# A change to a kernel

A Trainium2 kernel in Tile. Each change is traced through the code before it is run; then its result is given, and at the end why.

## The inputs

From the reference program:

~~~python
D_MODEL = 1024
BATCH = 1
SEQ = 512
DEPTH = 2
GRID_W = 64
CTX_LEN = 256
NA_HEADS = 8
HEAD_DIM = 64
NA_WIDTH = NA_HEADS * HEAD_DIM
WIN_H = 8
WIN_W = 16
SG_GROUPS = 4
SG_CHUNK = 128
SG_WIDTH = 512
D_FF = 2816
ROPE_THETA = 10000.0
EPS = 1e-6
N_MOD = 9
Q0, K0, V0 = 0, NA_WIDTH, 2 * NA_WIDTH
U0 = 3 * NA_WIDTH
VS0 = U0 + SG_WIDTH
G0 = VS0 + SG_WIDTH
IN_COLS = G0 + 2 * D_MODEL
kernel_name = "hybrid_na_gmlp_macaron_dit"
_drawn_inputs = setup_inputs
def setup_inputs(seed: int = 0) -> dict:
    key = jax.random.key(seed)
    ks = jax.random.split(key, 24)
    f32 = jnp.float32
    nrm = lambda k, shape, s: jax.random.normal(k, shape, f32) * s
    D, L = D_MODEL, DEPTH
    return {
        "x": nrm(ks[0], (BATCH, SEQ, D), 1.0),
        "c": nrm(ks[1], (BATCH, D), 1.0),
        "ctx": nrm(ks[2], (BATCH, CTX_LEN, D), 1.0),
        "c_ctx": nrm(ks[3], (D,), 1.0),
        "w_ada": nrm(ks[4], (L, D, N_MOD * D), 0.5 * D ** -0.5),
        "b_ada": nrm(ks[5], (L, N_MOD * D), 0.02),
        "norm_g": 1.0 + nrm(ks[6], (L, 3, D), 0.02),
        "w_ff1_up": nrm(ks[7], (L, D, 2 * D_FF), D ** -0.5),
        "w_ff1_down": nrm(ks[8], (L, D_FF, D), D_FF ** -0.5),
        "w_in": nrm(ks[9], (L, D, IN_COLS), D ** -0.5),
        "b_gate": nrm(ks[10], (L, 2 * D), 0.02),
        "rpb": nrm(ks[11], (L, NA_HEADS, 2 * WIN_H - 1, 2 * WIN_W - 1), 0.1),
        "ln_v_g": 1.0 + nrm(ks[12], (L, SG_WIDTH), 0.02),
        "ln_v_b": nrm(ks[13], (L, SG_WIDTH), 0.02),
        "w_s": nrm(ks[14], (L, SG_GROUPS, SG_CHUNK, SG_CHUNK), 0.5 * SG_CHUNK ** -0.5),
        "b_s": 1.0 + nrm(ks[15], (L, SG_GROUPS, SG_CHUNK), 0.02),
        "w_pa": nrm(ks[16], (L, NA_WIDTH, D), NA_WIDTH ** -0.5),
        "w_pb": nrm(ks[17], (L, SG_WIDTH, D), SG_WIDTH ** -0.5),
        "w_o": nrm(ks[18], (L, D, D), D ** -0.5),
        "w_ff2_up": nrm(ks[19], (L, D, 2 * D_FF), D ** -0.5),
        "w_ff2_down": nrm(ks[20], (L, D_FF, D), D_FF ** -0.5),
        "final_g": 1.0 + nrm(ks[21], (D,), 0.02),
    }
def setup_inputs(seed=0):
    import zlib
    import numpy as np
    out = dict(_drawn_inputs(seed))
    spreads = {}
    factors = {'ctx': 2.846,
     'norm_g': 7.295,
     'b_gate': 8.0,
     'rpb': 34.573,
     'ln_v_g': 31.945,
     'ln_v_b': 29.703,
     'b_s': 8.0,
     'final_g': 7.608}
    for name, (base, spread) in spreads.items():
        noise = np.random.default_rng([zlib.crc32(name.encode()), seed]).standard_normal(out[name].shape)
        drawn = base * np.exp(spread * noise) if base else spread * noise
        out[name] = __import__('jax').numpy.asarray(drawn.astype(out[name].dtype))
    for name, factor in factors.items():
        out[name] = (out[name] * factor).astype(out[name].dtype)
    return out
~~~

## The kernel

This version passes the check below. Parts that the changes do not touch are left out, as marked.

~~~python
import numpy as np
import concourse.bacc as bacc
import concourse.bass as bass
import concourse.tile as tile
from concourse import mybir
from concourse.bass_utils import run_bass_kernel_spmd
F32 = mybir.dt.float32
F32R = mybir.dt.float32r
AF = mybir.ActivationFunctionType
ALU = mybir.AluOpType
P = 128
D = 1024
KD = D // P
DEPTH = 2
NX = 512
NC = 256
T = NX + NC
GRID_W = 64
ROWS = NX // GRID_W
HEADS = 8
HD = 64
WIN_W = 16
F = 2816
NF = F // P
EPS = 1e-6
N_MOD = 9
MAINS = ((0, 4), (4, 4), (8, 4), (12, 4), (16, 4))
LAST = (20, 2)
H = T // 2
KQ = KD // 2
QUARTERS = ("a11", "a12", "s2", "s1", "s3", "s4", "a22")
ON_POOL = ("s1", "a22")
O_LAST = 3
MASKED = -1e30
BIG = 3e38
ROT = 8
EVERY = (2, 3)
LAG_T = 2
LEAD = 3
FIRST = (2, 1, 2)
UP_EVERY = 2
DOWN_EVERY = 2
EXTRAS = (0.85, 0.65, 0.85, 0)
MIX_EXTRAS = (1, 0.5)
QUIET = 5
START_EXTRAS = 1.6
STANDARD = (5, 3)
HOLD = 5
WAITS_END = (1, 2, 3)
AT_END = 5
HOLD_END = 4
LAG_W = 4
WAITS = ((1, 2, 3), (3, 2, 2))
CTX = (NX, NC)
HALVES = ((0, 256), (256, 256))
LAT = (0, NX)
BOTH = (CTX, LAT)
C_ADA = 0
C_NORM = DEPTH * N_MOD * KD
C_GATE = C_NORM + DEPTH * 3 * KD
C_FIN = C_GATE + DEPTH * 16
C_LNG = C_FIN + KD
C_LNB = C_LNG + DEPTH * 4
C_ALL = C_LNB + DEPTH * 4
def row_at(i):
    return 2 * (i % 4) + i // 4
def token_order():
    t2 = np.arange(NX)
    col = (t2 // ROWS - ROT) % GRID_W
    lat = row_at(t2 % ROWS) * GRID_W + col
    i = np.arange(P)
    chunk = (i % 2) * GRID_W + (i // 2 - ROT) % GRID_W
    ctx = np.concatenate([n * P + chunk for n in range(NC // P)])
    return lat, ctx, chunk
def rope_tables():
    lat, _, _ = token_order()
    n_freq = HD // 4
    freqs = (np.float32(10000.0) ** (-np.arange(n_freq, dtype=np.float32) / np.float32(n_freq))).astype(np.float32)
    rows = (lat // GRID_W).astype(np.float32)
    cols = (lat % GRID_W).astype(np.float32)
    ang = np.concatenate([rows[None, :] * freqs[:, None], cols[None, :] * freqs[:, None]], 0).astype(np.float32)
    a64 = ang.astype(np.float64)
    return np.stack(
        [np.tile(np.cos(a64).astype(np.float32), (4, 1)), np.tile(np.sin(a64).astype(np.float32), (4, 1))], 1
    )
def bias_layout(rpb):
    ci, r = np.divmod(np.arange(P), ROWS)
    jj, rk = np.divmod(np.arange(256), ROWS)
    dr = row_at(rk)[None, :] - row_at(r)[:, None] + ROWS - 1
    dc = jj[None, :] - ci[:, None] + ROT - 1
    mid = (jj[None, :] >= ci[:, None]) & (jj[None, :] < ci[:, None] + WIN_W)
    fix = ((jj >= ROT) & (jj < ROT + WIN_W))[None, :]
    kinds = (mid, np.where(ci[:, None] < ROT, fix, mid), np.where(ci[:, None] > ROT, fix, mid))
    out = np.empty((HEADS, P, 3, 256), np.float32)
    for k, ok in enumerate(kinds):
        g = rpb[:, dr, np.clip(dc, 0, 2 * WIN_W - 2)]
        g = np.where(ok[None], g, np.float32(MASKED))
        if k == 2:
            g = np.concatenate([g[..., 128:], g[..., :128]], -1)
        out[:, :, k] = g
    return out.reshape(HEADS, P, 768)
def cols_units(w, order=None):
    k, n = w.shape
    return w.reshape(k // P, P, n // P, P).transpose(2, 1, 0, 3).reshape(n // P, P, k)
def close_units(w):
    n = w.shape[0] // P
    return w.reshape(n, P, KD, P).transpose(2, 0, 1, 3).reshape(n, KD, P, P).transpose(0, 2, 1, 3).reshape(n, P, D)
def half_units(w):
    return w.reshape(2, 4, P, 2, 256).transpose(3, 0, 2, 1, 4).reshape(4, P, 1024)
def layout(inp):
    a = {k: np.asarray(v) for k, v in inp.items()}
    lat, ctx, chunk = token_order()
    d = {}
    xt = np.concatenate([a["x"][0][lat], a["ctx"][0][ctx]], 0).T
    d["xt"] = xt.reshape(KD, P, T)
    cond = np.stack([a["c"][0], a["c_ctx"]], -1)
    d["cond"] = cond.reshape(KD, P, 2).transpose(1, 0, 2)
    d["condb"] = np.broadcast_to(cond.T.reshape(2, 1, D), (2, P, D))
    d["ada"] = a["w_ada"].reshape(DEPTH, D, N_MOD, KD, P).transpose(0, 2, 3, 4, 1).reshape(-1, P, D)[2 * KD:]
    d["first"] = a["w_ada"][0][:, :2 * D].reshape(KD, P, 2, KD, P).transpose(3, 1, 0, 2, 4).reshape(KD, P, 2048)
    cols = [
        a["b_ada"].reshape(-1, P), a["norm_g"].reshape(-1, P), a["b_gate"].reshape(-1, P), a["final_g"].reshape(-1, P),
        a["ln_v_g"].reshape(-1, P), a["ln_v_b"].reshape(-1, P),
    ]
    d["cols"] = np.concatenate(cols, 0).T
    up, dm, dl, win, pab, om, ol = [], [], [], [], [], [], []
    e_cols = np.arange(HEADS)[:, None] * HD + 2 * np.arange(32)[None, :]
    qk = np.concatenate([np.concatenate([e_cols[g:g + 4].ravel(), e_cols[g:g + 4].ravel() + 1]) for g in (0, 4)])
    for l in range(DEPTH):
        for n in ("1", "2"):
            u = cols_units(a[f"w_ff{n}_up"][l])
            up.append(np.stack([u[:NF], u[NF:]], 1).reshape(2 * NF, P, D))
            w = a[f"w_ff{n}_down"][l]
            dm.append([cols_units(w[f * P:(f + m) * P]) for f, m in MAINS])
            dl.append(close_units(w[LAST[0] * P:]))
        w = a["w_in"][l]
        q = cols_units(w[:, :512][:, qk])
        k = cols_units(w[:, 512:1024][:, qk])
        win.append(np.concatenate([
            q, k, half_units(w[:, 1024:1536]), cols_units(w[:, 1536:2560]),
            cols_units(w[:, 2560:]),
        ], 0))
        pab.append(np.concatenate([cols_units(a["w_pa"][l]), cols_units(a["w_pb"][l])], 2))
        om.append(cols_units(a["w_o"][l][:(KD - O_LAST) * P]))
        ol.append(close_units(a["w_o"][l][(KD - O_LAST) * P:]))
    d["up"] = np.concatenate(up, 0)
    for p in range(len(MAINS)):
        d[f"dm{p}"] = np.concatenate([m[p] for m in dm], 0)
    d["dl"] = np.concatenate(dl, 0)
    d["win"] = np.concatenate(win, 0)
    d["pab"] = np.concatenate(pab, 0)
    d["om"] = np.concatenate(om, 0)
    d["ol"] = np.concatenate(ol, 0)
    d["bt"] = np.concatenate([bias_layout(a["rpb"][l]) for l in range(DEPTH)], 0)
    ws = a["w_s"][:, :, chunk][:, :, :, chunk]
    d["ws"] = ws.transpose(0, 3, 1, 2).reshape(DEPTH, P, 512)
    row = lambda v: np.broadcast_to(v.reshape(DEPTH, 1, 512), (DEPTH, P, 512))
    d["bs"] = row(a["b_s"][:, :, chunk])
    d["rope"] = rope_tables().reshape(P, 1024)
    pick = np.zeros((P, 2), np.float32)
    for c in range(2):
        pick[c::32, c] = 1
    d["eye"] = np.concatenate([np.eye(P, dtype=np.float32), pick], 1)
    return {k: np.ascontiguousarray(v) for k, v in d.items()}
class Unit:
    __slots__ = ("src", "n", "split", "raw", "hi", "lo", "eng")
    def __init__(self, src, n, split=True, eng="gpsimd"):
        self.src, self.n, self.split, self.eng = src, n, split, eng
        self.raw = self.hi = self.lo = None
    def loads(self):
        return 1
    def steps(self):
        return (None,) if self.split else ()
    def tiles(self):
        return 1 if self.n <= 512 else 2
class Pair:
    __slots__ = ("src", "raw", "q", "s3", "begun")
    def __init__(self, src):
        self.src, self.raw, self.q, self.s3, self.begun = src, [], {}, None, False
    def loads(self):
        return 2
    def steps(self):
        return QUARTERS
class Stream:
    def __init__(self, nc, pool, region, yielding, units, n_raw, n_w):
        self.nc, self.pool, self.region, self.yielding, self.units = nc, pool, region, yielding, units
        self.n_raw, self.n_w, self.room = n_raw, n_w, n_raw - 1
        self.load_of = [(u, i) for u in units for i in range(u.loads())]
        self.step_of = [(u, name) for u in units for name in u.steps()]
        self.at = {id(u): i for i, u in enumerate(units)}
# ... lines 191 to 197 left out
    def tile(self):
        return self.pool.tile([P, 1024], F32R, tag="wq", bufs=self.n_w, name="wq")
    def split(self, src, hi, lo, eng):
        self.nc.scalar.copy(out=hi, in_=src)
        eng.tensor_tensor(out=lo, in0=src, in1=hi.bitcast(F32), op=ALU.subtract)
    def quarter(self, u, name):
# ... lines 204 to 212 left out
        w = u.q[name] = self.tile()
# ... lines 214 to 230 left out
    def sum(self, out, x, y, op):
        self.nc.vector.tensor_tensor(out=out, in0=x, in1=y, op=op)
    def begin(self, u):
        if not u.begun:
            u.begun = True
            a, b = (t[:, :512] for t in u.raw)
            u.s3 = self.region("F").tile([P, 512], F32, tag="s3", name="s3")
            self.sum(u.s3, a, b, ALU.subtract)
            self.sum(b, b, u.raw[1][:, 512:], ALU.add)
    def next_step(self):
# ... lines 241 to 243 left out
        need = 1 if name else u.tiles()
        if self.loaded < self.first_load[id(u)] + u.loads() or self.w_live + need > self.n_w:
            return False
        if name:
            self.quarter(u, name)
        else:
            t = [self.tile() for _ in range(need)]
# ... lines 251 to 257 left out
    def next_load(self):
        if self.loaded == len(self.load_of) or self.raw_live >= self.room:
            return False
        u, i = self.load_of[self.loaded]
        raw = self.pool.tile([P, 1024], F32, tag="wraw", bufs=self.n_raw, name="wraw")
# ... lines 263 to 271 left out
    def advance(self, most=1):
        while True:
            moved = most > 0 and self.next_step()
            most -= moved
            if not (self.next_load() or moved):
                return
    def until(self, u, name):
        at = self.last_step[id(u), name]
        self.advance(max(0, at + 1 - self.done))
        while self.done <= at and self.yielding():
            self.advance(at + 1 - self.done)
        assert self.done > at, "weights not resident"
    def take(self, units):
        for u in units:
            assert u is self.units[self.used], "weights out of order"
            self.used += 1
            if isinstance(u, Unit):
                if u.split:
                    self.until(u, None)
                else:
                    self.advance(0)
                    assert u.raw is not None, "weights not resident"
    def drop(self, units):
        for u in units:
            if u.split:
                u.hi = u.lo = None
                self.w_live -= u.tiles()
            else:
                u.raw = None
                self.raw_live -= 1
        self.advance(0)
    def drop_quarter(self, u, name):
        u.q[name] = None
        self.w_live -= 1
class Core:
    def __init__(self, nc, tc, pools, A):
        self.nc, self.tc, self.A = nc, tc, A
        self.const, self.wts, self.big, self.tmp, self.psum, self.dram = pools
# ... lines 310 to 320 left out
    def t3(self, name, dt=F32):
        return self.big.tile([P, T], dt, tag="t3", bufs=self.n_t3, name=name)
    def ps(self, name="ps"):
        return self.psum.tile([P, 512], F32, tag="ps", bufs=8, name=name)
    def sm(self, n, name, bufs=4):
        return self.tmp.tile([P, n], F32, tag=name, bufs=bufs, name=name)
    def region(self, name):
        if name != self.region_of:
            if self.pool is not None:
                self.bt = self.rope = self.wsx = self.off = None
                self.pool[0].__exit__(None, None, None)
            self.pool = None
            if name:
                cm = self.tc.tile_pool(name=name, bufs=1, reuse_waits="tile")
                self.pool = (cm, cm.__enter__())
            self.region_of = name
        return self.pool and self.pool[1]
    def task(self, units, gen, own=False):
        self.tasks.append((units, gen, own))
    def background(self, gen):
        self.side.append(gen)
    def step(self):
        if self.tail:
            do = self.tail.pop(0)
            do and do()
        for side in (self.side2, self.side, self.side3):
            self.advance(side)
    @staticmethod
    def advance(side):
        if side:
            try:
                next(side[0])
            except StopIteration:
                side.pop(0)
    def modulate(self):
        left = bool(self.side3)
        self.advance(self.side3)
        return left
    def drain(self):
        while self.side or self.side2:
            self.step()
    def run(self):
        units = [u for us, _, _ in self.tasks for u in us]
        self.stream = Stream(self.nc, self.wts, self.region, self.modulate, units, self.n_raw, self.n_w)
        for us, gen, own in self.tasks:
            if own:
                us = []
            else:
                self.stream.take(us)
            for n in gen() or ():
                for _ in range(1 if n is None else n):
                    self.step()
# ... lines 373 to 376 left out
    def mm3(self, out, groups, w, xs, first, last):
        nc = self.nc
        wh, wl = w
        xh, xl = xs
        for g, (o, n) in enumerate(groups):
            nc.tensor.matmul(out[g][:, :n], lhsT=wh, rhs=xh[:, o:o + n], start=first, stop=False)
            nc.tensor.matmul(out[g][:, :n], lhsT=wh, rhs=xl[:, o:o + n], start=False, stop=False)
        for g, (o, n) in enumerate(groups):
            nc.tensor.matmul(out[g][:, :n], lhsT=wl, rhs=xh[:, o:o + n], start=False, stop=last)
    def block(self, out, groups, unit, ks, xs, every=4):
        n = len(ks)
        for i in range(n):
            w = (unit.hi[:, ks[i]:ks[i] + P], unit.lo[:, ks[i]:ks[i] + P])
            self.mm3(out, groups, w, xs[i], i == 0, i == n - 1)
            if (i + 1) % every == 0 and i + 1 < n:
                yield
    def setup(self):
        nc, A, const = self.nc, self.A, self.const
        self.cond = const.tile([P, 16], F32, name="cond")
        nc.scalar.dma_start(out=self.cond, in_=A["cond"].rearrange("p k c -> p (k c)"))
        eye = const.tile([P, P + 2], F32, name="eye")
        nc.scalar.dma_start(out=eye, in_=A["eye"])
        self.eye, self.sel2 = eye[:, :P], eye[:, P:]
        self.cols = const.tile([P, C_ALL], F32, name="cols")
        nc.scalar.dma_start(out=self.cols, in_=A["cols"])
        self.ones = const.tile([P, P], F32, name="ones")
        nc.vector.memset(self.ones, 1.0)
        self.silu_c = const.tile([P, 16], F32, name="silu_c")
# ... lines 405 to 411 left out
        self.scale1 = const.tile([P, KD], F32, name="scale1")
# ... lines 413 to 420 left out
        self.mods = [const.tile([P, N_MOD, 2, KD], F32, name=f"mods{l}") for l in range(DEPTH)]
        self.xs = self.dram.tile([KD, P, T], F32, name="xs")
        self.half_gate = const.tile([P, DEPTH * 16], F32, name="half_gate")
    def setup_late(self):
        nc = self.nc
        nc.vector.tensor_scalar(
            out=self.half_gate, in0=self.cols[:, C_GATE:C_GATE + DEPTH * 16], scalar1=0.5, scalar2=None, op0=ALU.mult
        )
    def tables(self):
        nc = self.nc
        pool = self.region("A")
        self.bt = [pool.tile([P, 1024], F32, tag=f"bt{i}", name="bt") for i in range(2)]
        self.rope = pool.tile([P, 1024], F32, name="rope")
        nc.sync.dma_start(out=self.rope, in_=self.A["rope"])
        for bt in self.bt:
            nc.gpsimd.memset(bt[:, 768:], 0.0)
    def conditions(self):
        self.condb = [self.const.tile([P, 1024], F32, name=f"condb{c}") for c in range(2)]
        self.products = self.const.tile([P, 1024], mybir.dt.bfloat16, name="products")
        for c in range(2):
            self.nc.sync.dma_start(out=self.condb[c], in_=self.A["condb"][c])
    def silu_conditions(self):
        for c in range(2):
            self.nc.scalar.activation(out=self.condb[c], in_=self.condb[c], func=AF.Silu)
# ... lines 445 to 461 left out
        def start(d, unit):
            self.stream.take([unit])
            self.side3.append(part(d, unit))
# ... lines 465 to 479 left out
    def extras(self, n):
        self.owed += n
        while self.owed >= 1:
            self.owed -= 1
            if self.extra:
                self.task(*self.extra.pop(0)[1])
    def require(self, l, idx):
        while self.extra and self.extra[0][0] <= (l, idx):
            self.task(*self.extra.pop(0)[1])
        def rest():
            while self.tail:
                do = self.tail.pop(0)
                do and do()
            while (l, idx) not in self.made and self.modulate():
                pass
        self.task([], rest)
    def mod(self, l, idx, d, grp):
        assert (l, idx) in self.made, (l, idx)
        return self.mods[l][:, idx, int(grp[0] >= NX), d:d + 1]
    @staticmethod
    def parts(grp):
        o, n = grp
        cut = min(max(NX - o, 0), n)
        return [(a, m, a - o) for a, m in ((o, cut), (o + cut, n - cut)) if m]
    def square(self, box, d, grp, eng=None, merge=True):
# ... lines 505 to 511 left out
        sums = box.setdefault(("sq", grp), [])
        if not merge or d in (0, 3, 6, 7):
            sums.append(sq)
        else:
            self.nc.gpsimd.tensor_tensor(out=sums[-1], in0=sums[-1], in1=sq, op=ALU.add)
    def rowsum(self, box, grp):
        n = grp[1]
        ps = self.ps("ss")
        tiles = box.pop(("sq", grp))
        for i, sq in enumerate(tiles):
            j = i % 4
            self.nc.tensor.matmul(
                ps[32 * j:32 * j + 32, :n], lhsT=self.ones[:, :32], rhs=sq, start=i < 4, stop=i + 4 >= len(tiles),
                skip_group_check=True, tile_position=(0, 32 * j),
            )
        return ps
# ... lines 528 to 602 left out
    def combine(self, l, i, h, whole, H):
# ... lines 604 to 606 left out
        tile = lambda name: pool.tile([P, T], F32R, tag="tw", bufs=3 * KQ, name=name)
# ... lines 608 to 623 left out
                    nc.vector.tensor_tensor(out=b, in0=hh[d].bitcast(F32), in1=hl[d].bitcast(F32), op=ALU.add)
                out.append(b)
            return out
        nxt = rows(0)
        for k in range(KQ):
            u, v = nxt
            if whole and k + 1 < KQ:
                nxt = rows(k + 1)
            sub(u[:, lo], u[:, hi], u[:, lo])
            sub(u[:, hi], v[:, hi], u[:, hi])
            sub(v[:, hi], v[:, hi], u[:, lo])
            sub(v[:, lo], v[:, lo], v[:, hi])
            yield
            t["t42"].append((tile("t42h"), tile("t42l")))
            self.parted(v[:, :2 * H], *(x[:, :2 * H] for x in t["t42"][-1]))
            if k % 2 == 0:
                t["t3"].append((tile("t3h"), tile("t3l")))
            c = slice((k % 2) * H, (k % 2) * H + H)
            self.parted(u[:, hi], *(x[:, c] for x in t["t3"][-1]))
            t["t1"].append(u)
            u = v = None
            if not whole and k + 1 < KQ:
                nxt = rows(k + 1)
            yield
        nxt = None
        self.combined = True
        while not self.may_settle:
            yield
        for k in range(KQ):
            u = t["t1"].pop(0)
            self.parted(u[:, :H], hh[k][:, H:2 * H], hl[k][:, H:2 * H])
            u = None
            if k % 2:
                yield
        self.settled = True
    def parted(self, src, hi, lo):
        self.nc.scalar.copy(out=hi, in_=src)
        self.nc.vector.tensor_tensor(out=lo, in0=src, in1=hi.bitcast(F32), op=ALU.subtract)
    def operand(self, h, name, k):
        H = self.half
        if name == "t3":
            tiles, o = self.t["t3"][k // 2], (k % 2) * H
        elif name in ("t2", "t4"):
            tiles, o = self.t["t42"][k], H * (name == "t2")
        else:
            row, o = {"b11": (k, 0), "t1": (k, H), "b21": (k + KQ, 0), "b22": (k + KQ, H)}[name]
            tiles = h[0][row], h[1][row]
        return tuple(t[:, o:o + H] for t in tiles)
    def seven(self, pair, name, other, ps, first, last, h):
        nc, H = self.nc, self.half
        self.stream.until(pair, name)
        w = pair.q[name]
        for k in range(KQ):
            wh, wl = w[:, k * P:(k + 1) * P], w[:, 512 + k * P:512 + (k + 1) * P]
            xh, xl = self.operand(h, other, k)
            nc.tensor.matmul(ps[:, :H], lhsT=wh, rhs=xh, start=first and k == 0, stop=False, skip_group_check=True)
            nc.tensor.matmul(ps[:, :H], lhsT=wh, rhs=xl, start=False, stop=False, skip_group_check=True)
            nc.tensor.matmul(
                ps[:, :H], lhsT=wl, rhs=xh, start=False, stop=last and k == KQ - 1, skip_group_check=True
            )
        self.stream.drop_quarter(pair, name)
    def new_h(self):
        return [self.t3("hh", F32R) for _ in range(KD)], [self.t3("hl", F32R) for _ in range(KD)]
    def split(self, name, src, grps):
        nc = self.nc
        hi = self.t3(name + "h", F32R)
        lo = self.t3(name + "l", F32R)
        o, n = grps[0][0], sum(g[1] for g in grps)
        nc.scalar.copy(out=hi[:, o:o + n], in_=src[:, o:o + n])
        nc.vector.tensor_tensor(
            out=lo[:, o:o + n], in0=src[:, o:o + n], in1=hi[:, o:o + n].bitcast(F32), op=ALU.subtract
        )
        return hi, lo
    def residual(self, l, idx, d, grp, ps):
        for p in self.parts(grp):
            o, n, at = p
            self.nc.vector.scalar_tensor_tensor(
                out=self.x[d][:, o:o + n], in0=ps[:, at:at + n], scalar=self.mod(l, idx, d, p), in1=self.x[d][:, o:o + n],
                op0=ALU.mult, op1=ALU.add,
            )
    def close(self, l, idx, units, xs, groups, box, after):
        ks = len(xs)
        def gen():
            left = list(units)
            self.nc.scalar.activation(out=self.sm(16, "nw")[:, :1], in_=self.ones[:, :1], func=AF.Sqrt)
            for gi, grp in enumerate(groups):
                if gi:
                    after(gi - 1)
                for d in range(KD):
                    ps = self.ps()
                    for k in range(ks):
                        i, c = divmod(d * ks + k, KD)
                        u = units[i]
                        if gi == 0 and u in left:
                            left.remove(u)
                            self.stream.take([u])
                        w = (u.hi[:, c * P:(c + 1) * P], u.lo[:, c * P:(c + 1) * P])
                        self.mm3([ps], [grp], w, xs[k](), k == 0, k == ks - 1)
                        if gi == len(groups) - 1 and c == KD - 1:
                            self.stream.drop([u])
                    self.residual(l, idx, d, grp, ps)
                    self.square(box, d, grp)
                    if gi == len(groups) - 1 and d >= HOLD:
                        self.hold = True
                    yield 2
            after(len(groups) - 1)
        self.task(units, gen, own=True)
    def opening(self, blocks, groups, h, done):
        def gen():
            out = [{} for _ in blocks]
            left = list(blocks)
            for gi, grp in enumerate(groups):
                self.drain_to(1 - gi)
                for o in out:
                    o[grp] = o[groups[0]][:, grp[0]:] if gi and groups == HALVES else self.ps()
                pairs = [(bi, k) for bi in range(len(blocks)) for k in range(KD)]
                pairs.sort(key=lambda p: (p[0] > 1, p[1]))
                for i, (bi, k) in enumerate(pairs):
                    u = blocks[bi]
                    if u in left:
                        left.remove(u)
                        self.stream.take([u])
                    self.mm3([out[bi][grp]], [grp], (u.hi[:, k * P:(k + 1) * P], u.lo[:, k * P:(k + 1) * P]),
                             (h()[0][k], h()[1][k]), k == 0, k == KD - 1)
                    if gi and (bi, k) == (1, KD - 1):
                        self.stream.drop(blocks[:2])
                        done([[o[g] for g in ((groups[0],) if groups == HALVES else sorted(groups))] for o in out])
                    if i % 2 == 1:
                        yield
            self.stream.drop(blocks[2:])
        self.task(blocks, gen, own=True)
    def drain_to(self, n):
        while len(self.side) > n:
            self.step()
    def ffn(self, l, f, groups, hbox, hgroups, xgroups, box, after, start=False):
        A = self.A
        base = l * 2 + f
        idx = 6 * f + 2
        wide = sum(n for _, n in groups)
        H = wide // 2
        j0 = STANDARD[not start]
        ups = [[Unit(A["up"][(base * NF + j) * 2 + s], 1024, eng="vector") for s in range(2)] if j < j0 else
               [Pair(A["up"][(base * NF + j) * 2:(base * NF + j) * 2 + 2])] for j in range(NF)]
        g = {}
        def act(j, out, grps):
            nc = self.nc
            s = self.t3("s")
            for gi, (o, n) in enumerate(grps):
                nc.scalar.activation(out=s[:, o:o + n], in_=out[0][gi][:, :n], func=AF.Silu)
                nc.vector.tensor_tensor(out=s[:, o:o + n], in0=s[:, o:o + n], in1=out[1][gi][:, :n], op=ALU.mult)
            self.tail += [None, lambda: g.__setitem__(j, self.split("g", s, groups))]
        def up_pair(j):
            nc = self.nc
            pair = ups[j][0]
            def gen():
                h = hbox["h"]
                while not self.combined:
                    self.step()
                self.stream.take([pair])
                x, y, z = self.ps("px"), self.ps("py"), self.ps("pz")
                c, e, s = self.t3("ce"), self.t3("ce"), self.t3("s")
                left, right = slice(0, H), slice(H, wide)
                add = lambda out, p, t: nc.vector.tensor_tensor(out=out, in0=p[:, :H], in1=t, op=ALU.add)
                silu = lambda t: nc.scalar.activation(out=t, in_=t, func=AF.Silu)
                copy = lambda out, p: nc.scalar.copy(out=out, in_=p[:, :H])
                self.seven(pair, "a11", "b11", x, True, False, h)
                copy(c[:, left], x)
                yield
                self.seven(pair, "a12", "b21", y, True, True, h)
                add(s[:, left], y, c[:, left])
                yield
                self.seven(pair, "s2", "t2", x, False, False, h)
                copy(c[:, right], x)
                silu(s[:, left])
                yield
                while not self.settled:
                    self.step()
                self.seven(pair, "s1", "t1", z, True, False, h)
                copy(e[:, left], z)
                yield
                self.seven(pair, "s3", "t3", x, False, False, h)
                add(e[:, right], x, e[:, left])
                yield
                self.seven(pair, "s4", "b22", z, False, True, h)
                add(s[:, right], z, c[:, right])
                yield
                self.seven(pair, "a22", "t4", x, False, True, h)
                nc.vector.tensor_tensor(out=s[:, left], in0=s[:, left], in1=x[:, :H], op=ALU.mult)
                silu(s[:, right])
                def product():
                    nc.vector.tensor_tensor(out=s[:, right], in0=s[:, right], in1=e[:, right], op=ALU.mult)
                def parts():
                    g[j] = self.split("g", s, groups)
                self.tail += [None, product, parts]
                yield
            self.task([pair], gen, own=True)
        outs = [[] for _ in range(NF)]
        def up(j):
            out = outs[j]
            def gen(u):
                ps = [self.ps() for _ in groups]
                yield from self.block(ps, groups, u, [k * P for k in range(KD)], list(zip(*hbox["h"])), UP_EVERY)
                out.append(ps)
                if len(out) == 2:
                    act(j, out, groups)
                yield
            for u in ups[j][1:] if j == 1 else ups[j]:
                self.task([u], lambda u=u: gen(u))
                if start:
                    self.extras(START_EXTRAS)
        def first():
            def done(out):
                act(0, out[:2], groups)
                outs[1].append(out[2])
                sums()
            self.opening(ups[0] + ups[1][:1], hgroups, lambda: hbox["h"], done)
        def begin():
            nc = self.nc
            blocks = ups[0] + ups[1][:1]
            held = {}
            def load(d):
                held[d] = [self.t3("ch") for _ in range(3)]
                for i, t in enumerate(held[d]):
                    n = min(KD - 3 * i, 3) * 256
                    nc.sync.dma_start(out=t[:, :n], in_=A["first"][d][:, 768 * i:768 * i + n])
            def raw(d):
                ch = held.pop(d)
                ps = self.ps("ada")
                for k in range(KD):
                    j = k % 4
                    nc.tensor.matmul(
                        ps[32 * j:32 * j + 32, :256], lhsT=self.cond32[:, 32 * k:32 * k + 32],
                        rhs=ch[k // 3][:, (k % 3) * 256:(k % 3) * 256 + 256], start=k < 4, stop=k >= 4,
                        skip_group_check=True, tile_position=(0, 32 * j),
                    )
                t = self.t3("adc")[:, :256]
                nc.scalar.copy(out=t, in_=ps[:, :256])
                held[d] = ps, t
            def fin(d):
                ps, t = held.pop(d)
                for i in range(2):
                    nc.tensor.matmul(
                        ps[:, 256 + 2 * i:258 + 2 * i], lhsT=t[:, i * P:(i + 1) * P], rhs=self.sel2, start=True, stop=True
                    )
                nc.vector.tensor_scalar(
                    out=self.mods[0][:, 0, :, d], in0=ps[:, 256:258], scalar1=self.cols[:, C_ADA + d:C_ADA + d + 1],
                    scalar2=None, op0=ALU.add,
                )
                nc.vector.tensor_scalar(
                    out=self.mods[0][:, 1, :, d], in0=ps[:, 258:260], scalar1=self.scale1[:, d:d + 1],
                    scalar2=self.cols[:, C_NORM + d:C_NORM + d + 1], op0=ALU.add, op1=ALU.mult,
                )
            def gen():
                stream = self.stream
                load(0)
                stream.room = 1
                stream.advance(0)
                load(1)
                stream.room = 2
                stream.advance(0)
                for d in range(KD):
                    for grp in groups:
                        self.square(box, d, grp, nc.vector if grp == CTX else None, False)
                hbox["h"] = self.new_h()
                norms = [self.norm(0, 0, box, hbox["h"], grp, (0, 1, 1), True) for grp in groups]
                step = lambda: [next(n) for n in norms]
                step()
                step()
                stream.advance(1)
                raw(0)
                stream.advance(1)
                step()
                fin(0)
                step()
                step()
                load(2)
                raw(1)
                stream.advance(1)
                stream.take(blocks)
                out = [[self.ps() for _ in groups] for _ in blocks]
                hh, hl = hbox["h"]
                load(3)
                for k in range(KD):
                    for i, (u, ps) in enumerate(zip(blocks, out)):
                        w = (u.hi[:, k * P:(k + 1) * P], u.lo[:, k * P:(k + 1) * P])
                        self.mm3(ps, groups, w, (hh[k], hl[k]), k == 0, k == KD - 1)
                        if i == 0 and k + 1 < KD:
                            fin(k + 1)
                            step()
                            step()
                    if k + 2 < KD:
                        raw(k + 2)
                    if k + 4 < KD:
                        load(k + 4)
                    elif k + 4 == KD:
                        stream.room = stream.n_raw - 1
                    yield 0
                stream.drop(blocks)
                act(0, out[:2], groups)
                outs[1].append(out[2])
                self.cond32 = None
                self.setup_late()
                self.conditions()
                self.silu_conditions()
            self.task(blocks, gen, own=True)
        def sums():
            self.combined = self.settled = self.may_settle = False
            self.side2.append(self.combine(l, 2 * f, hbox["h"], hbox.pop("whole", None), H))
        def free():
            self.may_settle = True
        def down(p):
            if p == 0:
                self.require(l, idx)
            f0, m = MAINS[p]
            for d in range(KD):
                u = Unit(A[f"dm{p}"][base * KD + d], m * P, eng="vector")
                def gen(d=d, u=u):
                    ps = [self.ps() for _ in groups]
                    while f0 + m - 1 not in g:
                        self.step()
                    yield from self.block(ps, groups, u, [k * P for k in range(m)], [g[f0 + k] for k in range(m)], DOWN_EVERY)
                    for gi, grp in enumerate(groups):
                        self.residual(l, idx, d, grp, ps[gi])
                    yield
                self.task([u], gen)
                if (p > 0 or not start) and (p < len(MAINS) - 1 or d < QUIET):
                    self.extras(EXTRAS[base])
        j = 0
        for p, (f0, m) in enumerate(MAINS):
            ahead = f0 + m + (not start or p > 0)
            while j < ahead if p < len(MAINS) - 1 else j < NF:
                (up_pair(j) if j >= j0 else up(j)) if j else begin() if start else first()
                j += 1
                if j == j0:
                    self.task([], free)
            if start and p == 0:
                self.task([], sums)
            down(p)
        self.require(*((l, 4) if f == 0 else (l + 1, 1)))
        units = [Unit(A["dl"][base * LAST[1] + k], 1024) for k in range(LAST[1])]
        self.close(l, idx, units, [lambda k=k: g[LAST[0] + k] for k in range(LAST[1])], xgroups, box, after)
    def finish(self, groups, box):
        nc = self.nc
        first = {}
        gain = lambda d: self.cols[:, C_FIN + d:C_FIN + d + 1]
        def slot(d, grp):
            i = d % 3
            if i == 0:
                first["t"] = self.t3("out")
            return first["t"][:, 256 * i:256 * i + 256]
        def out(d, grp):
            o, n = grp
            m = d % 3 + 1
            if m == 3 or d == KD - 1:
                nc.sync.dma_start(
                    out=self.A["out"][d + 1 - m:d + 1, :, o:o + n].rearrange("k p t -> p k t"),
                    in_=first["t"][:, :m * 256].rearrange("p (k t) -> p k t", t=256),
                )
        def scaled(d, grp, r):
            o, n = grp
            nc.vector.scalar_tensor_tensor(
                out=slot(d, grp), in0=self.x[d][:, o:o + n], scalar=gain(d), in1=r, op0=ALU.mult, op1=ALU.mult
            )
            out(d, grp)
        def steps(gi):
            grp = o, n = groups[gi]
            if gi == 0:
                for r in self.rstd(box, grp, WAITS_END, True):
                    yield
                first["r"] = r
                return
            gen = self.rstd(box, grp, (1, 1, 1))
            next(gen)
            yield
            next(gen)
            for d in range(AT_END):
                scaled(d, groups[0], first["r"])
            yield
            next(gen)
            for d in range(AT_END, KD):
                scaled(d, groups[0], first["r"])
            yield
            r = next(gen)
            for d in range(KD):
                scaled(d, grp, r)
        return lambda gi: self.background(steps(gi))
    def mixing(self, l, hbox, hgroups, xgroups, box, after):
        nc, A = self.nc, self.A
        groups = (LAT, CTX)
        qgroups = groups if l == 0 else (LAT,)
        wide = T if l == 0 else NX
        win = A["win"][36 * l:36 * l + 36]
        unit = lambda i: Unit(win[i], 1024)
        h = lambda: hbox["h"]
        st = {"qk": {}, "v": {}, "oa": {}, "u": {}, "vs": {}, "ready": set()}
        ks = [k * P for k in range(KD)]
        def spill():
            for d in range(KD):
                nc.gpsimd.dma_start(out=self.xs[d], in_=self.x[d])
        def rope(kind, g, out, grps):
            even, odd = out
            cos, sin = self.rope[:, :NX], self.rope[:, NX:]
            re, ro = self.t3("re"), self.t3("ro")
            cut = ROT * ROWS
            parts = ((0, NX, 0),) if kind == "k" else ((cut, NX - cut, 0), (0, cut, NX - cut))
            scale = HD ** -0.5 if kind == "q" else 1.0
            if len(grps) > 1:
                nc.scalar.activation(out=re[:, NX:], in_=even[1][:, :NC], func=AF.Copy, scale=scale)
                nc.scalar.activation(out=ro[:, NX:], in_=odd[1][:, :NC], func=AF.Copy, scale=scale)
            for dst, x0, x1, op in ((re, cos, sin, ALU.subtract), (ro, sin, cos, ALU.add)):
                for o, n, to in parts:
                    nc.vector.scalar_tensor_tensor(
                        out=dst[:, to:to + n], in0=even[0][:, o:o + n], scalar=scale, in1=x0[:, o:o + n], op0=ALU.mult,
                        op1=ALU.mult,
                    )
                yield
                b = self.t3("rb")[:, :NX]
                nc.vector.scalar_tensor_tensor(
                    out=b, in0=odd[0][:, :NX], scalar=scale, in1=x1, op0=ALU.mult, op1=ALU.mult
                )
                for o, n, to in parts:
                    nc.gpsimd.tensor_tensor(
                        out=dst[:, to:to + n], in0=dst[:, to:to + n], in1=b[:, o:o + n], op=op
                    )
                yield
            st["qk"][kind, g] = (re, ro)
        early = {}
        def qk(kind, g):
            us = [unit((0 if kind == "q" else 4) + 2 * g + s) for s in range(2)]
            grps = qgroups if kind == "q" else groups
            def gen():
                out = early.pop((kind, g), [])[:]
                for u in us[len(out):]:
                    ps = [self.ps() for _ in grps]
                    yield from self.block(ps, grps, u, ks, list(zip(*h())), EVERY[l])
                    out.append(ps)
                    yield
                self.side2.append(rope(kind, g, out, grps))
            if (kind, g) == ("k", 0):
                third = unit(0)
                def done(out):
                    early["q", 0] = [out[2][:len(qgroups)]]
                    self.side2.append(rope(kind, g, out[:2], grps))
                self.opening(us + [third], hgroups, h, done)
            else:
                self.task(us[1:] if (kind, g) == ("q", 0) else us, gen)
        def by_token(us, c, ps, at):
            hh, hl = h()
            for k in range(KD):
                u = us[k // 4]
                o = (k % 4) * 256
                wh, wl = u.hi[:, o:o + 256], u.lo[:, o:o + 256]
                for i, (t, w) in enumerate(((hh, wh), (hh, wl), (hl, wh))):
                    nc.tensor.matmul(
                        ps[:, at:at + 256], lhsT=c(t[k]), rhs=w, start=k == 0 and i == 0, stop=k == KD - 1 and i == 2
                    )
        def values(g):
            us = [unit(8 + 2 * g + s) for s in range(2)]
            def gen():
                v = st["v"][g] = [self.t3("v", F32R) for _ in range(4)]
                for tc in range(T // P):
                    ps = self.ps()
                    by_token(us, lambda t: t[:, tc * P:(tc + 1) * P], ps, 0)
                    for hh, m in ((0, 2), (2, 2)) if tc % 3 == 1 else ((0, 4),):
                        i, o = divmod(4 * tc + hh, 6)
                        to = v[i][:, o * P:(o + m) * P].rearrange("p (a z b) -> p a z b", z=2, b=HD)
                        src = ps[:, hh * HD:(hh + m) * HD].rearrange("p (a b) -> p a b", b=HD)
                        nc.scalar.copy(out=to[:, :, 0], in_=src)
                        nc.vector.tensor_tensor(
                            out=to[:, :, 1], in0=src, in1=to[:, :, 0].bitcast(F32), op=ALU.subtract
# ... lines 1094 to 1097 left out
        def restack(head):
            g, hh = divmod(head, 4)
            out = []
            for kind, n in (("q", wide), ("k", T)):
                t = self.t3("rs")
                for i, src in enumerate(st["qk"][kind, g] * 2):
                    nc.sync.dma_start(out=t[32 * i:32 * i + 32, :n], in_=src[32 * hh:32 * hh + 32, :n])
                out.append(t)
            bt = self.bt[head % 2]
            nc.sync.dma_start(out=bt[:, :768], in_=A["bt"][l * HEADS + head])
            return out
        def stacks(raw):
            q, k = raw
            qs, ka, kb = self.t3("qs", F32R), self.t3("ka", F32R), self.t3("kb", F32R)
            nc.scalar.copy(out=qs[:, :wide], in_=q[:, :wide])
            nc.gpsimd.tensor_tensor(
                out=qs[64:, :wide], in0=q[64:, :wide], in1=qs[64:, :wide].bitcast(F32), op=ALU.subtract
            )
            yield None
            nc.scalar.copy(out=ka, in_=k)
            nc.gpsimd.tensor_tensor(out=kb, in0=k, in1=ka.bitcast(F32), op=ALU.subtract)
            yield qs, ka, kb
        def keys(t, i):
            if i == 3:
                return t[:, :NX].rearrange("p (a b) -> p a b", b=P)[:, 0::3]
            return t[:, i * P:(i + 2) * P]
        def scores(item):
# ... lines 1125 to 1143 left out
            sp = self.pool[1].tile([P, 512], F32, tag="sp", bufs=4, name="sp")
# ... lines 1145 to 1150 left out
        def powers(item):
            sp, n, w = item["p"], item["n"], item["w"]
            nc.scalar.activation(
                out=sp[:, :n], in_=sp[:, :n], func=AF.Exp, bias=w[:, 0:1], scale=-1.0, accum_out=w[:, 1:2]
            )
        def shares(item):
            sp, n, w = item["p"], item["n"], item["w"]
            nc.vector.reciprocal(out=w[:, 2:3], in_=w[:, 1:2])
            nc.vector.tensor_scalar(out=sp[:, :n], in0=sp[:, :n], scalar1=w[:, 2:3], scalar2=None, op0=ALU.mult)
        def turn(item):
            sp, n = item["p"], item["n"]
            ps = self.ps("pt")
            for j in range(n // P):
                nc.tensor.transpose(ps[:, j * P:(j + 1) * P], sp[:, j * P:(j + 1) * P], self.eye)
            pt = self.pool[1].tile([P, 4, 2, P], F32R, tag="pt", bufs=3, name="ptt")
            m = n // P
            src = ps[:, :n].rearrange("p (a b) -> p a b", b=P)
            nc.scalar.copy(out=pt[:, :m, 0], in_=src)
            item["pt"], item["ps"] = pt, src
        def remains(item):
            pt, src = item["pt"], item["ps"]
            m = item["n"] // P
            nc.vector.tensor_tensor(out=pt[:, :m, 1], in0=src, in1=pt[:, :m, 0].bitcast(F32), op=ALU.subtract)
        def weighted(item):
# ... lines 1175 to 1187 left out
            key = 2 * g + hh // 2
            if key not in st["oa"]:
                st["oa"][key] = self.t3("oa")
            oa = st["oa"][key]
            t = self.pool[1].tile([P, 2 * P], F32, tag="ot", bufs=1, name="ot")
            nc.scalar.copy(out=t[:64, :], in_=ps[64:, :256])
            nc.vector.tensor_tensor(out=t[:64, :], in0=ps[:64, :256], in1=t[:64, :], op=ALU.add)
            cut = ROT * ROWS
            if not lat:
                parts = ((0, P, NX + i * P),)
            elif i == 3:
# ... lines 1199 to 1205 left out
        def attention():
# ... lines 1207 to 1209 left out
            per = len(ids) // HEADS
            while ("q", 0) not in st["qk"] or ("k", 0) not in st["qk"]:
                yield
            make = stacks(restack(0))
# ... lines 1214 to 1222 left out
            for n in range(len(ids) + LAG_W):
                hd = ids[n][0] if n < len(ids) else HEADS
                if hd < HEADS and n % per == 0:
                    while hd // 4 not in st["ready"]:
                        yield
                    cur = nxt
# ... lines 1229 to 1243 left out
                if hd + 1 < HEADS:
                    if n % per == 0:
                        while any((z, (hd + 1) // 4) not in st["qk"] for z in "qk"):
                            yield
                        make = stacks(restack(hd + 1))
# ... lines 1249 to 1253 left out
        def gating_loads():
            self.wsx = self.pool[1].tile([P, 4, 2, P], F32R, tag="wsx", name="wsx")
            self.off = self.pool[1].tile([P, 512], F32, tag="off", name="off")
            nc.sync.dma_start(out=self.off, in_=A["ws"][l])
        def gating_setup():
            w = self.off.rearrange("p (a b) -> p a b", b=P)
            nc.scalar.copy(out=self.wsx[:, :, 0], in_=w)
            ps = self.ps("off")
            nc.tensor.matmul(ps, lhsT=self.ones, rhs=self.off, start=True, stop=True)
            nc.vector.tensor_tensor(
                out=self.wsx[:, :, 1], in0=w, in1=self.wsx[:, :, 0].bitcast(F32), op=ALU.subtract
            )
            for g in range(4):
                s = slice(g * P, (g + 1) * P)
                b = self.cols[:, C_LNB + l * 4 + g:][:, :1]
                nc.vector.tensor_scalar(out=self.off[:, s], in0=ps[:, s], scalar1=b, scalar2=None, op0=ALU.mult)
        def u_block(f):
            un = unit(12 + f)
            def gen():
                ps = [self.ps() for _ in qgroups]
                yield from self.block(ps, qgroups, un, ks, list(zip(*h())), EVERY[l])
                st["u"][f] = self.t3("u")
                for gi, (o, n) in enumerate(qgroups):
                    nc.scalar.copy(out=st["u"][f][:, o:o + n], in_=ps[gi][:, :n])
                yield
            self.task([un], gen)
        n_ch = wide // P
        def tokens(n):
            if n < 4:
                return lambda t: t[:, n:NX:4]
            return lambda t: t[:, n * P:(n + 1) * P]
# ... lines 1285 to 1350 left out
            def gelu(t, n):
                nc.scalar.activation(out=t[:, :n], in_=t[:, :n], func=AF.Gelu_apprx_tanh)
# ... lines 1353 to 1396 left out
        def gates(d):
            for s in range(2):
# ... lines 1399 to 1413 left out
                self.task([un], gen)
                if l or d >= KD // 2:
                    self.extras(MIX_EXTRAS[l])
        def join():
            st["ab"] += [self.split("ob", st["u"].pop(i), ((0, wide),)) for i in range(4)]
            st["m"] = {}
# ... lines 1420 to 1439 left out
            def gen():
                if d == 0:
                    self.x = [None] * KD
                for e in ([0, 1] if d == 0 else [d + 1] if d + 1 < KD else []):
                    self.x[e] = self.t3("x")
                    nc.gpsimd.dma_start(out=self.x[e][:, :wide], in_=self.xs[e][:, :wide])
                ps = [self.ps() for _ in qgroups]
                n = KD - O_LAST
                yield from self.block(ps, qgroups, un, ks[:n], [st["m"][k] for k in range(n)], 2)
                for gi, grp in enumerate(qgroups):
                    self.residual(l, 5, d, grp, ps[gi])
                yield
# ... lines 1452 to 1480 left out
def program(nc, tc, A):
    from contextlib import ExitStack
    with ExitStack() as es:
        pools = [
            es.enter_context(tc.tile_pool(name="const", bufs=1)),
            es.enter_context(tc.tile_pool(name="wts", bufs=1)),
            es.enter_context(tc.tile_pool(name="big", bufs=1)),
            es.enter_context(tc.tile_pool(name="tmp", bufs=1)),
            es.enter_context(tc.tile_pool(name="psum", bufs=8, space=bass.MemoryType.PSUM)),
            es.enter_context(tc.tile_pool(name="dram", bufs=1, space=bass.MemoryType.DRAM)),
# ... lines 1491 to 1498 left out
            def then(l, i, groups, sums=False):
                def after(gi):
                    if gi == 0:
                        hbox["h"] = core.new_h()
                        hbox["whole"] = [] if sums else None
                    core.background(core.norm(l, i, box, hbox["h"], groups[gi], WAITS[gi], whole=hbox["whole"]))
                return after
# ... lines 1506 to 1512 left out
def launch(d):
    nc = bacc.Bacc("TRN2", target_bir_lowering=False, num_devices=1, dynamic_dma_scratch_size=2048)
    A = {n: nc.dram_tensor(n, a.shape, F32, kind="ExternalInput").ap() for n, a in d.items()}
    A["out"] = nc.dram_tensor("out", (KD, P, NX), F32, kind="ExternalOutput").ap()
    with tile.TileContext(nc) as tc:
        program(nc, tc, A)
    return run_bass_kernel_spmd(nc, [d], core_ids=[0]).results[0]["out"]
def kernel(**inputs):
    lat, _, _ = token_order()
    got = np.asarray(launch(layout(inputs))).reshape(D, NX)
    out = np.empty((1, NX, D), np.float32)
    out[0, lat] = got.T
    return out
~~~

## The check

Each version is built for the chip and then run in the instruction-level simulator with its race detector on. The run must end, and the outputs must be finite and agree with the reference within bounds. A version can fail by a data race, a semaphore race, a deadlock, NaN or inf, wrong values, a read of memory that it has not written, or a refusal by the build. The simulator fills memory that was never written with NaN and refuses most reads of bytes that still belong to an earlier tile. Tile gives a tile its slot at its first write; tiles of one tag take their slots in the order in which the code first writes them, while other ready work may be reordered; a deadlock over slots is found when the kernel is built. The race detector takes semaphore waits and drains, with what follows from them, as order. Queue order serves between TensorE's matmuls and transposes, except in the row-tile case below; on another engine it does not order a compute instruction's write after an earlier compute instruction's read, whatever the distance. It also counts as data races, when nothing orders them, two engines on one PSUM bank and 32-partition quadrant, reads included; two matmuls from different row tiles of one tiling mode into one bank and quadrant; and two Pool instructions in which different Q7 cores both read or both write the same 16 partitions, the cores being counted from each operand's start partition. A wait on an engine's compute instruction covers its earlier compute instructions. Most reads of SBUF or PSUM bytes last written under another tensor's name are refused, padding included.

## Change 1, to the kernel above

~~~diff
--- before.py
+++ after.py
@@ -44,7 +44,7 @@
 MIX_EXTRAS = (1, 0.5)
 QUIET = 5
 START_EXTRAS = 1.6
-STANDARD = (5, 3)
+STANDARD = (5, 3, 3, 4)
 HOLD = 5
 WAITS_END = (1, 2, 3)
 AT_END = 5
@@ -761,7 +761,7 @@
         idx = 6 * f + 2
         wide = sum(n for _, n in groups)
         H = wide // 2
-        j0 = STANDARD[not start]
+        j0 = STANDARD[base]
         ups = [[Unit(A["up"][(base * NF + j) * 2 + s], 1024, eng="vector") for s in range(2)] if j < j0 else
                [Pair(A["up"][(base * NF + j) * 2:(base * NF + j) * 2 + 2])] for j in range(NF)]
         g = {}
~~~

### Trace

1. The diff in order.
 - Hunk 1: `STANDARD` grows from `(5, 3)` to `(5, 3, 3, 4)`.
 - Hunk 2: `j0 = STANDARD[base]`, with `base = l * 2 + f`. This selects which up blocks are `Unit`s and which are `Pair`s, and where `free` is queued. It touches tags `t3`, `wq`, `wraw`, `s3`, `tw` and the up PSUM banks.

2. Which calls change? base runs 0..3, so the four-entry tuple is in range. `begin` writes `self.mods[0]` and reads `A["first"]`, so `start` belongs to base 0: old value 5, new 5. Bases 1 and 2 had `STANDARD[True]` = 3 and still do. Base 3 goes from 3 to 4. Only `j = 3` of the last feed-forward turns from a quarter scheme into two standard blocks. The calls in `program` are left out.

3. Source bytes. A unit reads `A["up"][(base * NF + j) * 2 + s]`. For base 3, j = 3 these are rows 138 and 139, the same two rows that the `Pair` sliced as 138:140. `up` has 2*2*44 = 176 rows. Row 0 of the pair is the silu half in both forms: `act` applies Silu to `out[0]` and multiplies by `out[1]`. Same function, same `g[3]`.

4. Task order at base 3. For p = 0, `ahead = 0 + 4 + 1 = 5`. The trips are j=0 `first()`, j=1 `up(1)` with its second unit only, `up(2)`, `up(3)`; j becomes 4, equals j0, and `free` is queued; then `up_pair(4)` and `down(0)`. For p = 1, `ahead` = 9 and pairs 5..8 follow. The last p runs j up to 22. `j == j0` is met exactly once, so `may_settle` is still set.

5. Does `up(3)` read h after it has been altered? `combine` replaces `hh[k][:, H:2 * H]` for k < 4 only past `while not self.may_settle`. `sums()` in `done` sets all three flags False during `first`, and `free` is a task behind `up(3)`. Every matmul of `up(3)` is therefore traced before the settling writes, and Tile adds the write-after-read waits. Had `free` stayed at 3, this would be wrong; it moved with j0.

6. Can pair 4 hang in its Python loops? Between `done` and pair 4 stand one unit of `up(1)`, two of `up(2)` and two of `up(3)`, at four yields each: 20 steps. `combine` needs about eight to reach its waiting loop, so `combined` is set. After `free`, the loop yields at k = 1 and k = 3, and then sets `settled`. Pair 4 steps three times before `while not self.settled`, and that loop steps on. It ends.

7. Slots of `t3`: are the four `t1` rows, if they live there, now held too long? `rows` is left out, so take the worse case. x takes 8 and h 16. During `up(3)`: g0..g2 = 6, s = 1, t1 = 4, sum 35. At pair 4, c is written with g0..g2, the old s and four t1 rows: 6+1+1+4+24 = 36. One step frees two rows; e is first written after settling. The unchanged tail of the same call already holds g16..g20 (10), c, e, s (3) and 24, that is 37. The new peak stays below that.

8. `wq` and `wraw`. A unit needs two `wq` tiles and one raw; a pair needs one `wq` per quarter and two raws. `up(2)` followed by a pair was already the sequence; now `up(3)` precedes it. `until` advances up to the unit wanted, and earlier units are dropped. How `next_load` and `run` do the drops is partly left out, but no combination new in kind appears. `take` order equals task order, so "weights out of order" cannot fire.

9. Region "F": a pair's `begin` asks for it, and would open it if it were not open. With one pair fewer ahead, the first `begin` comes later, never earlier, so it does not close an earlier region sooner.

10. PSUM. `up(3)` allocates one bank per group and unit, two for LAT alone, against three for a pair. Both banks go through tag `ps` and are read by `act` before reuse. The start and stop flags come from `mm3`, one group per bank, so no accumulation group clears another's bits, as the Trainium skill's PSUM page warns.

11. `down(0)` waits on `while 3 not in g`; `act(3)` queues `[None, split]`, popped in two steps of pair 4. `EXTRAS[3]` is 0, so no modulation work is displaced; `require` still completes what is pending.

12. Numerically, a direct product replaces a seven-product one: no new error. The riskiest access is `up(3)` reading the right half of `hh`, closed by `free` being queued at `j == j0`. The forecast is a pass, with unseen slot counts as the remaining doubt.

Verdict before the run: it passes the check (chance of passing: 88 in 100).

### Result

The version deadlocked.

~~~text
DeadlockException: Deadlock detected!
Tile wraw_24242 (needed by I-24243, InstDMACopy from kernel.py::267) is waiting for a slot of tag 'wraw' (without tag= or offset=, a tile's tag is its name) of pool 'wts' (bufs=5); all of that tag's slots are held by wraw_24007, wraw_24055, wraw_24162, wraw_24173, wraw_24220.
Tile gl_24210 (needed by I-24212, InstTensorTensor from kernel.py::693) is waiting for a slot of tag 't3' of pool 'big' (bufs=37); all of that tag's slots are held by ce_24193, gh_23934, gh_24047, gh_24124, gh_24209, gl_23935, gl_24048, gl_24125, hb_23641, hb_23658, hb_23662, hb_23680, hh_23544, hh_23545, hh_23546, hh_23547, hh_23548, hh_23549, hh_23550, hh_23551, hl_23552, hl_23553, hl_23554, hl_23555, hl_23556, hl_23557, hl_23558, hl_23559, s_24187, x_23220, x_23222, x_23250, x_23275, x_23305, x_23330, x_23355, x_23380.
If the tiles on a line above must be live at the same time, raise bufs= for their tag or give some of them another tag.
  line 1522, in kernel: got = np.asarray(launch(layout(inputs))).reshape(D, NX)
  line 1517, in launch: with tile.TileContext(nc) as tc:
~~~

## Trying a fix

The `t3` line sets it off: all 37 slots are held by x 8, `hh`/`hl` 16, `hb` 4 (likely the `t1` rows), seven parts of g0..g3, the `s` of `act(3)` and pair 4's `ce_24193`; `gl_24210` would be the 38th. `j0 = STANDARD[base]` with 4 makes `g[3]` a third direct product still unsplit when settling begins. After a11, one `step` first pops the `tail` entry that splits `g[3]`, and only then advances `combine`, whose `parted` frees two rows. Step 7 counted 36 at c and left these two new tiles out. The settling subtract is also a Vector instruction, traced behind I-24212, so the wait evidently closes on itself; the full `wraw` line is likely a consequence. A repair can free rows before that split. `free` is the place: every reader of the old halves is traced by then.

~~~diff
--- before.py
+++ after.py
@@ -932,4 +932,5 @@
         def free():
             self.may_settle = True
+            self.advance(self.side2)
         def down(p):
             if p == 0:
~~~

`combine` has reached its waiting loop, so the added advance settles k = 0 and 1 before pair 4 writes c: 35 falls to 33, c makes 34, the split 36, and then `s` leaves. The later 37 is unchanged. Readers of the overwritten halves are traced earlier, so Tile orders them. All bases now settle one step sooner, which only releases rows earlier. The remaining doubt is a `wraw` or `wq` wait of its own. Chance of passing: 84 in 100.

The patched version passed the check.

The pass confirms that settling two rows before the g3 split removes the deadlock; the patched version was not run on a chip. It cures the fault by lowering demand and keeps all of change 1, but every base now advances `side2` earlier. "a third direct product" is false: with g0 it is the fourth. That the `hb` tiles are the `t1` rows, and that the wait closed through the Vector engine, remain inferences; the body of `rows`, on which the first rests, is not printed.

## Why change 1 failed

The rule is the message's own: a tile waits until a slot of its tag is free. Tile gives the slot at the first write and keeps those writes in code order, so a deferred split counts where `tail` pops it. Before the change the same moment held one finished product fewer, two tiles, and so came to 36, which fitted.

On a chip. The build stops while the instructions are being ordered, so no program exists and nothing reaches a chip.

The trace in hindsight. Step 7 went wrong. After the write of `c` it went straight to "One step frees two rows; e is first written after settling", though the split of g3 is written in that same step and ahead of the rows. The peak it should have formed is 38, above the 37 that it found at the tail of the call, so "The new peak stays below that" is false.

Step 11 fed this: "popped in two steps of pair 4" is false. `act` runs before the final `yield` of `up(3)`, so that step takes the `None`, and one step of pair 4 is enough. The order of `step`, the final `yield` and `self.tail += [None, ...]` were all printed. Step 6's count of 20 steps is short by the five yields that `opening` still makes after `done`; more steps only help its conclusion, which stands. Step 12's doubt about unseen slot counts was fair as to the capacity, since only the message gives 37; the demand could be formed from the step's own assumptions.

Why the settling work was not ordered ahead of the split is not shown directly. The pass shows only that tracing part of it earlier is enough.

To carry over. When a change moves the switch from one kind of block to another, count the tag's tiles at each deferred write around the switch, in the exact order in which the step function pops its queues. Count both output halves of a split together with its source, and do not rely on a tile whose last use comes later in the code being freed in time.
